# A change to a kernel

A Trainium2 kernel in Tile. Each change is traced through the code before it is run; then its result is given, and at the end why.

## The inputs

From the reference program:

~~~python
D_MODEL = 1024
BATCH = 1
SEQ = 1024
DEPTH = 1
CHUNK = 64
HEAD_DIM = 64
M_HEADS = 4
R_HEADS = 6
W_HEADS = 6
M_WIDTH = M_HEADS * HEAD_DIM
R_WIDTH = R_HEADS * HEAD_DIM
W_WIDTH = W_HEADS * HEAD_DIM
MIX_WIDTH = M_WIDTH + R_WIDTH + W_WIDTH
CONV_WIDTH = 4
W_LORA = 64
A_LORA = 64
G_LORA = 128
D_FF = -(-8 * D_MODEL // (3 * 256)) * 256
M_COLS = 4 * M_WIDTH + 2 * M_HEADS
R_COLS = 4 * R_WIDTH
W_COLS = 3 * W_WIDTH + W_LORA + A_LORA + G_LORA
P_COLS = M_COLS + R_COLS + W_COLS
RMS_EPS = 1e-6
HEAD_LN_EPS = 1e-5
RWKV_LN_EPS = 64e-5
ROPE_BASE = 10000.0
M_INIT = -1e30
kernel_name = "hybrid_mlstm_retention_rwkv7_trunk"
_first_inputs = setup_inputs
_narrow_inputs = setup_inputs
~~~

The reference program's inputs, by name, type and shape:

~~~text
x: float32 [1, 1024, 1024]
w_in: float32 [1, 1024, 3976]
ln1_g: float32 [1, 1024]
ln2_g: float32 [1, 1024]
lnf_g: float32 [1024]
m_conv: float32 [1, 4, 512]
m_b_i: float32 [1, 4]
m_b_f: float32 [1, 4]
m_ln_g: float32 [1, 256]
rw_mu: float32 [1, 1408]
rw_w0: float32 [1, 384]
rw_w_up: float32 [1, 64, 384]
rw_a0: float32 [1, 384]
rw_a_up: float32 [1, 64, 384]
rw_g_up: float32 [1, 128, 384]
rw_k_k: float32 [1, 384]
rw_k_a: float32 [1, 384]
rw_r_k: float32 [1, 384]
rw_ln_g: float32 [1, 384]
rw_ln_b: float32 [1, 384]
w_out: float32 [1, 1024, 1024]
w_gate: float32 [1, 1024, 2816]
w_up: float32 [1, 1024, 2816]
w_down: float32 [1, 2816, 1024]
~~~

## The kernel

This version passes the check below. Parts that the changes do not touch are left out, as marked.

~~~python
import math
from contextlib import ExitStack
import numpy as np
import concourse.bass as bass
import concourse.tile as tile
from concourse import mybir
from concourse._compat import with_exitstack
F32 = mybir.dt.float32
F32R = mybir.dt.float32r
AF = mybir.ActivationFunctionType
ALU = mybir.AluOpType
AX = mybir.AxisListType
PSUM = bass.MemoryType.PSUM
DRAM = bass.MemoryType.DRAM
P = 128
T = 1024
D = 1024
HF = 512
KT = 8
# ... lines 20 to 26 left out
VEC = {}
# ... lines 28 to 35 left out
CST = {}
# ... lines 37 to 45 left out
def trunk_kernel(ctx: ExitStack, tc: tile.TileContext, a: dict, out: bass.AP):
    nc = tc.nc
    V, S, G, PE, SY = nc.vector, nc.scalar, nc.gpsimd, nc.tensor, nc.sync
    const = ctx.enter_context(tc.tile_pool(name="const", bufs=1))
    act = ctx.enter_context(tc.tile_pool(name="act", bufs=4))
    dram = ctx.enter_context(tc.tile_pool(name="dram", bufs=1, space=DRAM))
    wp = ctx.enter_context(tc.tile_pool(name="wp", bufs=2))
    ev = ctx.enter_context(tc.tile_pool(name="ev", bufs=4))
    ps_a = ctx.enter_context(tc.tile_pool(name="ps_a", bufs=2, space=PSUM))
# ... lines 55 to 58 left out
        return ps_a.tile([P, HF], F32, name="acc", tag="acc")
    def misc_tile():
        return ps_m.tile([P, HF], F32, name="misc", tag="misc")
    def chain_tile():
        return ps_c.tile([P, HF], F32, name="chain", tag="chain")
# ... lines 64 to 66 left out
    SY.dma_start(out=vec, in_=a["vec"])
    def vc(name, i=0):
        lo = VEC[name][0] + i
        return vec[:, lo:lo + 1]
    def cc(name):
        lo, hi = CST[name]
        return cst[:, lo:hi]
    def split_hi(hi, src, scale=1.0):
        S.activation(hi, src, AF.Copy, scale=scale)
    def split_lo(lo, src, hi, eng=None):
        (eng or V).tensor_tensor(lo, src, hi.bitcast(F32), ALU.subtract)
    def w_raw(src):
        raw = wp.tile([P, KT, P], F32, name="wraw", tag="wraw")
# ... lines 80 to 98 stand in the diff
            PE.matmul(ps[:, t:t + 1], lhsT=acc[:, t * P:(t + 1) * P], rhs=ones1, start=True, stop=True)
        ms = pool.tile([P, KT], F32, name="ms", tag=f"ms{tag}")
        V.tensor_scalar(ms[:, :ntt], ps[:, :ntt], 1.0 / D, RMS_EPS, ALU.mult, ALU.add)
        G.tensor_tensor(dst[:, :ntt], ms[:, :ntt], neghalf[:, :ntt], ALU.pow)
    def rms_expand(ps, rstd, t0, n):
        for t in range(n):
            PE.matmul(ps[:, t * P:(t + 1) * P], lhsT=rstd[:, t0 + t:t0 + t + 1].broadcast_to([P, P]),
                      rhs=ident, start=True, stop=True)
    two = (0, 1)
    y_dram = [dram.tile([HF, D], F32, name=f"y_dram{h}", tag=f"y_dram{h}") for h in two]
    gate_dram = [dram.tile([KT, P, HF], F32, name=f"gate_dram{h}", tag=f"gate_dram{h}") for h in two]
    add_dram = [dram.tile([3, P, HF], F32, name=f"add_dram{h}", tag=f"add_dram{h}") for h in two]
    mqk_dram = [dram.tile([4, P, HF], F32, name=f"mqk_dram{h}", tag=f"mqk_dram{h}") for h in two]
    rqk_dram = [dram.tile([6, P, HF], F32, name=f"rqk_dram{h}", tag=f"rqk_dram{h}") for h in two]
    v_dram = [dram.tile([HF, 640], F32, name=f"v_dram{h}", tag=f"v_dram{h}") for h in two]
    GT = const.tile([P, 2, KT, 4], F32, name="GT")
    rstd = const.tile([P, KT], F32, name="rstd_x")
    rdec = const.tile([P, KT, 6], F32, name="rdec")
# ... lines 117 to 126 stand in the diff
            return t[:, 0:HF]
        n = int(np.prod(shape[1:]))
        v = t[:shape[0], 0:n]
        if len(shape) == 3:
# ... lines 131 to 137 stand in the diff
    sqa = [tmp(name="sqa") for _ in two]
    cst = const.tile([P, NCST], F32, name="cst")
    for h in range(2):
        sl = slice(h * HF, (h + 1) * HF)
        for k in range(KT):
            xt = etmp(name="xt")
            SY.dma_start(out=xt, in_=a["xT"][:, k, sl])
# ... lines 145 to 149 left out
            else:
                sq = tmp(name="sq")
# ... lines 152 to 171 left out
    up = sb.tile([P, 384], F32, name="up", tag="up")
    SY.dma_start(out=up, in_=a["wa_up"])
    for h in range(2):
        rms_stats(sb, sqa[h], 4, "a", rstd[:, 4 * h:4 * h + 4])
        ps = misc_tile()
        rms_expand(ps, rstd, 4 * h, 4)
# ... lines 178 to 194 stand in the diff
            else:
                G.tensor_copy(p[:, 0:1], carry)
            evict(ps, h, p[:, 1:HF + 1])
            if h == 0:
                G.tensor_copy(carry, p[:, HF:HF + 1])
# ... lines 200 to 211 stand in the diff
        PE.matmul(pa, lhsT=up[64:128, ch], rhs=wa[h][64:128, :], start=True, stop=True)
        th = tmp(name="th")
        S.activation(th, pa, AF.Tanh, scale=0.5, bias=ha0[:, i:i + 1])
        kk = tmp(name="kk")
        S.activation(kk, k, AF.Copy, scale=vc("k_k", i))
        t1 = tmp(name="t1")
        S.activation(t1, kk, AF.Square)
# ... lines 219 to 227 stand in the diff
        pb = misc_tile()
        PE.matmul(pb, lhsT=cc("bones"), rhs=t1, start=True, stop=True)
        V.tensor_tensor(t1, pb, v, ALU.mult)
        S.activation(t1, t1, AF.Identity, bias=vc("ln_b", i))
        SY.dma_start(out=add_dram[h][i], in_=t1)
        pw = misc_tile()
        PE.matmul(pw, lhsT=up[0:64, ch], rhs=wa[h][0:64, :], start=True, stop=True)
        cs = tmp(name="cs")
        S.activation(cs, pw, AF.Tanh, scale=0.5, bias=hw0[:, i:i + 1])
        V.tensor_scalar(cs, cs, 0.5, 0.5, ALU.mult, ALU.add)
        for z in (slice(0, 256), slice(256, 512)):
            V.tensor_tensor_scan(cs[:, z], data0=cc("reset"), data1=cs[:, z], initial=0.0, op0=ALU.mult, op1=ALU.add)
        er = tmp((P, 8, 65), "er")
        G.memset(er[:, :, 0:1], 1.0)
# ... lines 242 to 247 stand in the diff
                PE.matmul(pe[rows_of(q), t * P:(t + 1) * P],
                          lhsT=rn[:, 2 * t + q:2 * t + q + 1].broadcast_to([P, 64]), rhs=ident,
                          start=True, stop=True)
# ... lines 251 to 257 stand in the diff
            V.tensor_tensor(kb[rows, :, q, :], c3(th)[rows], c3(ek)[rows], ALU.mult)
# ... lines 259 to 264 stand in the diff
                pgm = misc_tile()
                g4 = pgm.rearrange("p (c x) -> p c x", c=4)
                for c in range(4):
                    PE.matmul(g4[:, c, :], lhsT=kb[rows, c0 + c, :, :].rearrange("p a t -> p (a t)"),
                              rhs=E[rows, c0 + c, q, 128:256], start=True, stop=True)
                cs4 = slice(c0, c0 + 4)
                msk = cc("mask_k").unsqueeze(1).broadcast_to([P, 4, 64])
                V.tensor_tensor(E[orow, cs4, q, 192:256], g4[rows, :, 0:64], msk[rows], ALU.mult)
                V.tensor_tensor(E[orow, cs4, q, 128:192], g4[orow, :, 0:64], msk[orow], ALU.mult)
                V.tensor_tensor(E[:, cs4, q, 64:128], g4[:, :, 64:128],
                                cc("mask_r").unsqueeze(1).broadcast_to([P, 4, 64]), ALU.mult)
# ... lines 276 to 281 stand in the diff
            for c in range(4):
                PE.transpose(out=pt[:, c * P:(c + 1) * P], in_=kb[:, c0 + c, :, :].rearrange("p a t -> p (a t)"),
                             identity=ident)
            S.copy(out=E[:, c0:c0 + 4, :, 0:64], in_=pt.rearrange("p (c q d) -> p c q d", c=4, q=2))
        X = sb.tile([P, 8, 2, 64], F32, name="X", tag="X", bufs=2)
        pt = misc_tile()
        for t in range(4):
            PE.transpose(out=pt[:, t * P:(t + 1) * P], in_=v[:, t * P:(t + 1) * P], identity=ident)
        p4 = pt.rearrange("p (t q d) -> p t q d", t=4, q=2)
        S.copy(out=X[64:128, 1::2, 0, :], in_=p4[64:128, :, 0, :])
# ... lines 292 to 350 stand in the diff
                if first:
                    st = sb.tile([P, 64], F32, name="st", tag="st", bufs=2)
                    G.memset(st, 0.0)
                    for q in range(2):
                        G.memset(X[rows_of(q), 0, q, :], 0.0)
                chn = chain_tile()
                pm = sb.tile([P, 64], F32, name="pm", tag="pm", bufs=2)
                for q in range(2):
                    PE.matmul(chn[rows_of(1 - q), 0:64], lhsT=E[:, c, q, 128:192], rhs=X[:, c, q, :],
                              start=True, stop=True)
                V.tensor_copy(pm, chn[:, 0:64])
                for q in range(2):
                    PE.matmul(chn[rows_of(q), 64:128], lhsT=E[rows_of(1 - q), c, q, 192:256], rhs=pm[rows_of(1 - q), :],
                              start=True, stop=True)
                S.copy(out=X[0:64, c, 0, :], in_=chn[0:64, 64:128])
                V.tensor_copy(X[64:128, c, 1, :], chn[64:128, 64:128])
                for q in range(2):
# ... lines 368 to 374 stand in the diff
                        V.scalar_tensor_tensor(nX[d, n, q, :], in0=st[d, :], scalar=dl[d, c:c + 1],
                                               in1=chn[d, 128:192], op0=ALU.mult, op1=ALU.add)
                        G.tensor_copy(nst[d, :], nX[d, n, q, :])
                for q in range(2):
                    d, o = rows_of(q), rows_of(1 - q)
                    PE.matmul(chn[o, 192:256], lhsT=E[:, c, q, 64:128], rhs=X[:, c, q, :], start=True, stop=False)
                    PE.matmul(chn[o, 192:256], lhsT=E[d, c, q, 192:256], rhs=st[d, :], start=False, stop=True)
# ... lines 382 to 400 stand in the diff
                pg = att_tile()
                PE.matmul(pg, lhsT=gup[:, i * P:(i + 1) * P], rhs=s, start=True, stop=True)
# ... lines 403 to 417 stand in the diff
                V.scalar_tensor_tensor(cv, in0=p[:, w:w + HF], scalar=vc("conv", 4 * j + w), in1=cv,
                                       op0=ALU.mult, op1=ALU.add)
            th = etmp(name="mth")
            S.activation(th, cv, AF.Tanh, scale=0.5)
# ... lines 422 to 436 stand in the diff
            los += [lo[:, k, :] for k in range(4)]
        for t in range(KT):
            ps = acc_tile()
            o = ps[:, 0:n]
            h, ts = t // 4, slice((t % 4) * P, (t % 4) * P + P)
            for k in range(KT):
                PE.matmul(o, lhsT=xh[h][:, k, ts], rhs=his[k], start=(k == 0), stop=False)
# ... lines 444 to 465 stand in the diff
            S.activation(th, x, AF.Tanh, scale=0.5)
            V.tensor_scalar(th, th, 0.5, 0.5, ALU.mult, ALU.add)
            if j < 2:
                V.tensor_scalar(th, th, vc("m_ln_g", j), None, ALU.mult)
# ... lines 470 to 475 stand in the diff
    def aw_tile(name):
        return at.tile([P, 768], F32, name=name, tag="aw", bufs=2)
    def av_tile(name):
        return at.tile([P, 384], F32, name=name, tag="av", bufs=2)
    def mlstm_gates():
# ... lines 481 to 488 left out
        V.scalar_tensor_tensor(t0, in0=gf, scalar=-1.0, in1=gf, op0=ALU.mult, op1=ALU.min)
        S.activation(t0, t0, AF.Exp)
        S.activation(t0, t0, AF.Ln, bias=1.0)
        V.scalar_tensor_tensor(t0, in0=gf, scalar=0.0, in1=t0, op0=ALU.min, op1=ALU.subtract)
        V.tensor_tensor_scan(gf, data0=ones, data1=t0, initial=0.0, op0=ALU.mult, op1=ALU.add)
        V.tensor_tensor(gg, gi, gf, ALU.subtract)
        V.tensor_tensor_scan(t1, data0=ones, data1=gg, initial=M_INIT, op0=ALU.mult, op1=ALU.max)
        bl_d = dram.tile([2, 32], F32, name="bl_d", tag="bl_d")
        SY.dma_start(out=bl_d[0].unsqueeze(1), in_=t1[:, P - 1:P])
        SY.dma_start(out=bl_d[1].unsqueeze(1), in_=gf[:, P - 1:P])
# ... lines 499 to 505 left out
        SY.dma_start(out=mp_d.rearrange("(c h) -> h c", h=4), in_=mp[:, 0:8])
        mpl = at.tile([32, 1], F32, name="mpl", tag="mpl")
        SY.dma_start(out=mpl, in_=mp_d.unsqueeze(1))
# ... lines 509 to 512 left out
        SY.dma_start(out=g_d, in_=t1)
        V.tensor_tensor(gf, gf, t1, ALU.add)
        S.activation(gf, gf, AF.Exp, scale=-1.0)
        S.activation(gi, t1, AF.Exp, scale=-1.0, bias=mpl)
        S.activation(t0, gg, AF.Exp, bias=ng)
        V.tensor_scalar(t0, t0, 0.125, None, ALU.mult)
        dec = at.tile([32, 1], F32, name="dec", tag="dec")
        S.activation(dec, mpl, AF.Exp, bias=ng)
        d_d = dram.tile([32], F32, name="d_d", tag="d_d")
        SY.dma_start(out=d_d.unsqueeze(1), in_=dec)
# ... lines 523 to 530 left out
        S.copy(out=tok, in_=pt[:, 0:P].rearrange("p (w c h) -> p w c h", w=4, c=8))
# ... lines 532 to 535 left out
    def mlstm_chunk(c):
        h2, sl = chunk_of(c)
        mq = aq_tile("mq")[:, 0:512].rearrange("p (k t) -> p k t", k=4)
        SY.dma_start(out=mq, in_=mqk_dram[h2][:, :, sl].rearrange("k p t -> p k t"))
        MV = av_tile("MV")[:, 0:260].rearrange("p (h d) -> p h d", h=4)
        G.memset(MV[:, :, 64:65], 1.0)
        SY.dma_start(out=MV[:, :, 0:64], in_=v_dram[h2][sl, 0:256].rearrange("p (h d) -> p h d", d=64))
        w = aw_tile("grep")[:, 0:512].rearrange("p (h t) -> p h t", h=4)
        SY.dma_start(out=w, in_=mg["g_d"][4 * c:4 * c + 4, :].unsqueeze(0).broadcast_to([P, 4, P]))
# ... lines 545 to 550 stand in the diff
            rows = rows_of(q)
            pss = att_tile()
# ... lines 553 to 564 left out
            if c:
                V.tensor_tensor(dst, p4[:, 1], mg["iw"][:, c, q::2].unsqueeze(2).broadcast_to([P, 2, 65]), ALU.mult)
                V.tensor_tensor(dst, dst, p4[:, 0], ALU.add)
# ... lines 568 to 570 left out
        V.scalar_tensor_tensor(dn, in0=hh[:, :, 64], scalar=-1.0, in1=hh[:, :, 64], op0=ALU.mult, op1=ALU.max)
        V.tensor_tensor(dn, dn, mg["emr"][:, c, :], ALU.max)
# ... lines 573 to 578 stand in the diff
        for p in range(2):
            PE.transpose(out=pk[:, p * P:(p + 1) * P], in_=mq[:, 2 + p, :], identity=ident)
        ks = at.tile([P, 384], F32, name="mks", tag="ak")[:, 0:256].rearrange("p (h d) -> p h d", d=64)
        V.tensor_tensor(ks, pk[:, 0:256].rearrange("p (h d) -> p h d", d=64),
                        mg["sw"][:, c, :].unsqueeze(2).broadcast_to([P, 4, 64]), ALU.mult)
        pc = att_tile()
        p3 = pc[:, 0:130].rearrange("p (a e) -> p a e", a=2)
        for p in range(2):
            for q in range(2):
                PE.matmul(p3[rows_of(q), p, :], lhsT=ks[:, 2 * p + q, :], rhs=MV[:, 2 * p + q, :], start=True, stop=True)
        nw = at.tile([P, 2, 65], F32, name="CS", tag="CS", bufs=2)
        if c == 0:
            S.copy(out=nw, in_=p3)
        else:
            for p in range(2):
# ... lines 594 to 599 stand in the diff
        rs = aw_tile("rs")[:, 0:768].rearrange("p (k t) -> p k t", k=6)
        rot = at.tile([P, 2, P], F32, name="rot", tag="rot")
        SY.dma_start(out=rot, in_=a["rot"][:, :, c * P:(c + 1) * P])
        src = rqk_dram[h2][:, :, sl].rearrange("k p t -> p k t")
        SY.dma_start(out=rq, in_=src)
        for b in range(4):
            SY.dma_start(out=rs[b * 32:(b + 1) * 32], in_=src[(b ^ 1) * 32:(b ^ 1) * 32 + 32])
        RV = av_tile("RV")
        SY.dma_start(out=RV, in_=v_dram[h2][sl, 256:640])
# ... lines 609 to 614 stand in the diff
            rows = rows_of(q)
            pss = att_tile()
            for p in range(3):
                PE.matmul(pss[:, p * P:(p + 1) * P], lhsT=rq[rows, 3 + p, :], rhs=rq[rows, p, :], start=True, stop=True)
            V.tensor_tensor(sw[:, q], pss[:, 0:384].rearrange("p (a j) -> p a j", a=3),
                            cc("tri").unsqueeze(1).broadcast_to([P, 3, P]), ALU.mult)
            po = att_tile()
            p3 = po[:, 0:192].rearrange("p (a e) -> p a e", a=3)
            for p in range(3):
                hd = 2 * p + q
                PE.matmul(p3[:, p, :], lhsT=sw[:, q, p, :], rhs=RV[:, hd * 64:hd * 64 + 64], start=True, stop=(c == 0))
                if c:
# ... lines 627 to 632 stand in the diff
        for p in range(3):
            PE.transpose(out=pk[:, p * P:(p + 1) * P], in_=rq[:, 3 + p, :], identity=ident)
        ks = at.tile([P, 384], F32, name="rks", tag="ak")
        S.copy(out=ks, in_=pk[:, 0:384])
        pr = att_tile()
        p3 = pr[:, 0:192].rearrange("p (a e) -> p a e", a=3)
        for p in range(3):
            for q in range(2):
                hd = slice((2 * p + q) * 64, (2 * p + q) * 64 + 64)
                PE.matmul(p3[rows_of(q), p, :], lhsT=ks[:, hd], rhs=RV[:, hd], start=True, stop=True)
        nw = at.tile([P, 3, 64], F32, name="RR", tag="RR", bufs=2)
        if c:
            V.tensor_tensor(nw, p3, RR["t"], ALU.add)
            G.tensor_tensor(nw, nw, cc("cdec").unsqueeze(2).broadcast_to([P, 3, 64]), ALU.mult)
# ... lines 647 to 652 stand in the diff
        SY.dma_start(out=add, in_=add_dram[h2][:, :, sl].rearrange("k p t -> p k t"))
        for j in range(2):
            y = tmp((P, 8, 64), "y")
            SY.dma_start(out=y, in_=y_dram[h2][sl, j * HF:(j + 1) * HF].rearrange("p (h d) -> p h d", d=64))
            gate = etmp(name="gate").rearrange("p (k t) -> p k t", k=4)
            SY.dma_start(out=gate, in_=gate_dram[h2][4 * j:4 * j + 4, :, sl].rearrange("k p t -> p k t"))
            mean = at.tile([P, 8], F32, name="mean", tag="mean", bufs=2)
            V.tensor_reduce(mean, y, AX.X, ALU.add)
            V.tensor_scalar(mean, mean, 1.0 / 64, None, ALU.mult)
            V.tensor_tensor(y, y, mean.unsqueeze(2).broadcast_to([P, 8, 64]), ALU.subtract)
            sq = tmp((P, 8, 64), "ysq")
            S.activation(sq, y, AF.Square)
            var = at.tile([P, 8], F32, name="var", tag="var", bufs=2)
            V.tensor_reduce(var, sq, AX.X, ALU.add)
            V.scalar_tensor_tensor(var, in0=var, scalar=1.0 / 64, in1=cc("eps")[:, 8 * j:8 * j + 8], op0=ALU.mult, op1=ALU.add)
            G.tensor_tensor(var, var, neghalf[:, 0:8], ALU.pow)
            V.tensor_tensor(y, y, var.unsqueeze(2).broadcast_to([P, 8, 64]), ALU.mult)
            pt = att_tile()
            for k in range(4):
                PE.transpose(out=pt[:, k * P:(k + 1) * P], in_=y[:, 2 * k:2 * k + 2, :].rearrange("p a d -> p (a d)"), identity=ident)
            p3 = pt.rearrange("p (k t) -> p k t", k=4)
            yt = tmp((P, 4, P), "yt")
            if j == 0:
                V.tensor_tensor(yt, p3, gate, ALU.mult)
            else:
                V.tensor_tensor(yt[:, 0, :], p3[:, 0], gate[:, 0, :], ALU.mult)
                for i in range(3):
                    V.scalar_tensor_tensor(yt[:, 1 + i, :], in0=p3[:, 1 + i], scalar=vc("ln_g", i), in1=add[:, i, :],
                                           op0=ALU.mult, op1=ALU.add)
                G.tensor_tensor(yt[:, 1:4, :], yt[:, 1:4, :], gate[:, 1:4, :], ALU.mult)
# ... lines 683 to 748 stand in the diff
        for f0 in range(0, FT, GRP):
            ah, al, dh, dl = [], [], [], []
            for f in range(f0, f0 + GRP):
                wg = load_w(a["w_gate"][f])
                wu = load_w(a["w_up"][f])
                a_h = sb.tile([P, 2, HF], F32R, name="a_h", tag="a_h", bufs=4)
                a_l = sb.tile([P, 2, HF], F32R, name="a_l", tag="a_l", bufs=4)
# ... lines 756 to 773 left out
            for h in range(2):
                for d in range(KT):
                    ps = chain_tile()
# ... lines 777 to 781 left out
        for h in range(2):
            sqa = sb.tile([P, HF], F32, name="sqa3", tag="sqa3", bufs=1)
            for k in range(KT):
                if k == 0:
                    S.activation(sqa, x2[h][:, k, :], AF.Square)
                else:
                    sq = etmp(name="sq3")
                    S.activation(sq, x2[h][:, k, :], AF.Square)
                    V.tensor_tensor(sqa, sqa, sq, ALU.add)
            rs = sb.tile([P, 4], F32, name="rsc", tag="rsc")
            rms_stats(sb, sqa, 4, "c", rs)
            pr = misc_tile()
# ... lines 794 to 798 left out
def _constants():
    f = np.float32
    c = np.zeros((P, NCST), f)
    def put(name, val):
        lo, hi = CST[name]
# ... lines 804 to 822 left out
    rot = np.stack([np.concatenate([cos] * 4), np.concatenate([-sin, sin, -sin, sin])], axis=1)
    return c, np.ascontiguousarray(rot, f)
def _layout(inp):
# ... lines 826 to 829 left out
    def tiles(cols):
        return w[:, cols].reshape(KT, P, -1).transpose(1, 0, 2)
    mo, ro, wo = 0, 1032, 2568
# ... lines 833 to 835 left out
    cm += [range(ro + i * P, ro + (i + 1) * P) for i in range(6)]
# ... lines 837 to 843 stand in the diff
    ar["w_out"] = np.ascontiguousarray(g["w_out"][0].reshape(KT, P, KT, P).transpose(2, 1, 0, 3))
    for n in ("w_gate", "w_up"):
        ar[n] = np.ascontiguousarray(g[n][0].reshape(KT, P, FT, P).transpose(2, 1, 0, 3))
    ar["w_down"] = np.ascontiguousarray(g["w_down"][0].reshape(FT, P, KT, P))
    vec = np.zeros((P, NVEC), np.float32)
    def put(name, val):
        lo, hi = VEC[name]
        vec[:, lo:hi] = val
    col = lambda v: v.reshape(-1, P).T
# ... lines 853 to 880 left out
~~~

## The check

Each version is built for the chip and then run in the instruction-level simulator with its race detector on. The run must end, and the outputs must be finite and agree with the reference within bounds. A version can fail by a data race, a semaphore race, a deadlock, NaN or inf, wrong values, a read of memory that it has not written, or a refusal by the build. The simulator fills memory that was never written with NaN and refuses most reads of bytes that still belong to an earlier tile. Tile gives a tile its slot at its first write; tiles of one tag take their slots in the order in which the code first writes them, while other ready work may be reordered; a deadlock over slots is found when the kernel is built.

## Change 1, to the kernel above

~~~diff
--- before.py
+++ after.py
@@ -80,19 +80,44 @@
         SY.dma_start(out=raw, in_=src)
         return raw
     def w_split(raw, eng=None):
-        hi = wp.tile([P, 1056], F32R, name="whi", tag="whi")[:, 0:1024].rearrange("p (k c) -> p k c", k=KT)
-        lo = wp.tile([P, 1056], F32R, name="wlo", tag="wlo")[:, 0:1024].rearrange("p (k c) -> p k c", k=KT)
+        hi = wp.tile([P, 1024], F32R, name="whi", tag="whi").rearrange("p (k c) -> p k c", k=KT)
+        lo = wp.tile([P, 1024], F32R, name="wlo", tag="wlo").rearrange("p (k c) -> p k c", k=KT)
         for ks in (slice(0, 4), slice(4, 8)):
             split_hi(hi[:, ks], raw[:, ks])
             split_lo(lo[:, ks], raw[:, ks], hi[:, ks], eng)
         return hi, lo
     def load_w(src, eng=None):
         return w_split(w_raw(src), eng)
-    def three(ps, hi, lo, xh, xl):
-        for k in range(KT):
+    def three(ps, hi, lo, xh, xl, ks=range(KT)):
+        for k in ks:
             PE.matmul(ps, lhsT=hi[:, k, :], rhs=xh[:, k, :], start=(k == 0), stop=False)
             PE.matmul(ps, lhsT=hi[:, k, :], rhs=xl[:, k, :], start=False, stop=False)
             PE.matmul(ps, lhsT=lo[:, k, :], rhs=xh[:, k, :], start=False, stop=(k == KT - 1))
+    clock, events = [0.0], {}
+    def signal(name, after=0.0):
+        events[name] = clock[0] + after
+    def weave(gens, sharing):
+        live = [[0.0, None, g] for g in gens + sharing]
+        holder = None
+        while live:
+            ready = [math.inf if (holder and s is not holder and s[2] in sharing) else
+                     max(s[0], events.get(s[1], math.inf)) if s[1] else s[0] for s in live]
+            clock[0] = max(clock[0], min(ready))
+            s = next(s for s, r in zip(live, ready) if r <= clock[0])
+            got = next(s[2], None)
+            if s is holder:
+                holder = None
+            if got is None:
+                live.remove(s)
+            elif isinstance(got, str):
+                s[0], s[1] = clock[0], got
+            else:
+                clock[0] += got[0]
+                s[0], s[1] = clock[0] + got[1], None
+                if len(got) == 3:
+                    holder = s
+    HALVES = (range(0, 2), range(2, 4), range(4, 6), range(6, 8))
+    PART = 6 * 0.214
     def rms_stats(pool, acc, ntt, tag, dst):
         ps = misc_tile()
         for t in range(ntt):
@@ -117,10 +142,12 @@
     RS = const.tile([P, T], F32, name="RS")
     def rows_of(q):
         return slice(q * 64, (q + 1) * 64)
+    big = ctx.enter_context(tc.tile_pool(name="big", bufs=2))
     ph1 = ctx.enter_context(ExitStack())
     sb = ph1.enter_context(tc.tile_pool(name="sb", bufs=1, reuse_waits="tile"))
     at = ph1.enter_context(tc.tile_pool(name="at", bufs=1, reuse_waits="tile"))
     NT = 10
+    CHAIN, INV, ATT, LN = 3.2, 0.35, 1.5, 2.0
     def tmp(shape=None, name="t"):
         t = sb.tile([P, 520], F32, name=name, tag="t", bufs=NT)
         if shape is None:
@@ -131,7 +158,7 @@
             v = v.rearrange("p (a b) -> p a b", b=shape[2])
         return v
     def etmp(n=HF, name="e"):
-        return ev.tile([P, 520], F32, name=name, tag="ev")[:, 0:n]
+        return ev.tile([P, 516], F32, name=name, tag="ev")[:, 0:n]
     xh = [act.tile([P, KT, HF], F32R, name="act", tag="act") for _ in two]
     xl = [act.tile([P, KT, HF], F32R, name="act", tag="act") for _ in two]
     raw0 = w_raw(a["w_cm"][0])
@@ -178,17 +205,21 @@
         S.copy(out=RS[:, h * HF:(h + 1) * HF], in_=ps)
     G.tensor_tensor(rdec, rstd.unsqueeze(2).broadcast_to([P, KT, 6]), cc("kdec").unsqueeze(1).broadcast_to([P, KT, 6]),
                     ALU.mult)
-    def proj(idx):
+    def proj(idx, done):
         hi, lo = first_w if idx == 0 else load_w(a["w_cm"][idx], G)
         for h in range(2):
             ps = acc_tile()
-            three(ps, hi, lo, xh[h], xl[h])
-            yield h, ps
+            for ks in HALVES:
+                three(ps, hi, lo, xh[h], xl[h], ks)
+                if ks.stop < KT:
+                    yield PART, 0.0, True
+            done(h, ps)
+            yield (PART, 0.0, True) if h == 0 else (PART, 0.0)
     def evict(ps, h, dst):
         V.tensor_tensor(dst, ps, RS[:, h * HF:(h + 1) * HF], ALU.mult)
-    def shift_mix(idx, alloc_p, alloc_m):
+    def shift_mix(idx, alloc_p, alloc_m, done):
         carry = sb.tile([P, 1], F32, name="carry", tag="carry", bufs=2)
-        for h, ps in proj(idx):
+        def mix(h, ps):
             p = alloc_p()
             if h == 0:
                 G.memset(p[:, 0:1], 0.0)
@@ -200,12 +231,33 @@
             m = alloc_m()
             S.activation(m, p[:, 1:HF + 1], AF.Copy, scale=omu[:, idx:idx + 1])
             V.scalar_tensor_tensor(m, in0=p[:, 0:HF], scalar=vc("mu", idx), in1=m, op0=ALU.mult, op1=ALU.add)
-            yield h, m
+            done(h, m)
+        yield from proj(idx, mix)
     wa = []
-    for h, m in shift_mix(0, lambda: tmp((P, HF + 1), "rp"), lambda: sb.tile([P, HF], F32, name="wa", tag="wa", bufs=2)):
+    def take_wa(h, m):
         S.activation(m[0:64, :], m[0:64, :], AF.Tanh)
         wa.append(m)
+    rkv = {}
+    def rwkv_proj():
+        yield from shift_mix(0, lambda: tmp((P, HF + 1), "rp"), lambda: sb.tile([P, HF], F32, name="wa", tag="wa", bufs=2), take_wa)
+        for i in range(3):
+            if i:
+                yield f"taken{i - 1}"
+            for n, j in (("r", 2), ("k", 5), ("v", 8)):
+                def take(h, m):
+                    rkv[n, i, h] = m
+                    if n == "v":
+                        signal(f"rkv{i}{h}", 1.5)
+                yield from shift_mix(j + i, lambda: tmp((P, HF + 1), "rp"), tmp, take)
     c3 = lambda z: z.rearrange("p (c t) -> p c t", t=64)
+    hv, hv_E = {}, {}
+    def rwkv_prep():
+        for i in range(3):
+            for h in range(2):
+                yield f"rkv{i}{h}"
+                if i:
+                    yield f"chain{i - 1}{h}"
+                yield from rwkv_half(i, h, *(rkv[n, i, h] for n in "rkv"))
     def rwkv_half(i, h, r, k, v):
         ch = slice(i * P, (i + 1) * P)
         pa = misc_tile()
@@ -219,9 +271,10 @@
         pn = misc_tile()
         for t in range(4):
             PE.matmul(pn[:, 2 * t:2 * t + 2], lhsT=t1[:, t * P:(t + 1) * P], rhs=cc("ind"), start=True, stop=True)
-        rn = sb.tile([P, 8], F32, name="rn", tag="rn", bufs=2)
+        rn = sb.tile([P, 8], F32, name="rn", tag="rn")
         V.tensor_scalar(rn, pn[:, 0:8], 1e-24, None, ALU.max)
         G.tensor_tensor(rn, rn, neghalf[:, 0:8], ALU.pow)
+        yield 0.8, 0.0
         S.activation(t1, th, AF.Identity, scale=hka[:, i:i + 1], bias=oka[:, i:i + 1])
         V.tensor_tensor(k, k, t1, ALU.mult)
         V.scalar_tensor_tensor(t1, in0=r, scalar=vc("r_k", i), in1=k, op0=ALU.mult, op1=ALU.mult)
@@ -242,6 +295,9 @@
         S.activation(er[:, :, 1:65], c3(cs), AF.Exp, scale=-EDEC)
         ek = cs
         S.activation(ek, cs, AF.Exp, scale=EDEC)
+        if h:
+            signal(f"taken{i}", 3.0)
+        yield 1.7, 4.0
         pe = misc_tile()
         for t in range(4):
             for q in range(2):
@@ -251,7 +307,7 @@
         V.tensor_tensor(kk, kk, pe, ALU.mult)
         V.tensor_scalar(th, th, -0.5, -0.5, ALU.mult, ALU.add)
         V.tensor_tensor(th, th, kk, ALU.mult)
-        E = sb.tile([P, 8, 2, 256], F32, name="E", tag="E", bufs=2)
+        E = big.tile([P, 8, 2, 256], F32, name="E", tag="E")
         kb = sb.tile([P, 8, 2, 64], F32, name="kb", tag="kb")
         for q in range(2):
             rows = rows_of(q)
@@ -259,6 +315,7 @@
             V.tensor_tensor(kb[rows, :, 1 - q, :], c3(k)[rows], c3(ek)[rows], ALU.mult)
             V.tensor_tensor(E[rows, :, q, 128:192], c3(kk)[rows], er[rows, :, 0:64], ALU.mult)
             V.tensor_tensor(E[rows, :, q, 192:256], c3(r)[rows], er[rows, :, 1:65], ALU.mult)
+        yield 0.9, 4.5
         for q in range(2):
             rows, orow = rows_of(q), rows_of(1 - q)
             for c0 in range(0, 8, 4):
@@ -276,6 +333,9 @@
         dl = sb.tile([P, 8], F32, name="dl", tag="dl", bufs=3)
         G.tensor_copy(dl, er[:, :, 64])
         inv = rwkv_inverse_issue(i, h, E)
+        hv_E[i, h] = E, inv
+        signal(f"ab{i}{h}", 3.0)
+        yield 3.6, 3.0
         V.tensor_tensor(kb, kb, er[:, :, 64:65].unsqueeze(3).broadcast_to([P, 8, 2, 64]), ALU.mult)
         for c0 in range(0, 8, 4):
             pt = misc_tile()
@@ -292,59 +352,76 @@
         S.copy(out=X[0:64, 0::2, 1, :], in_=p4[0:64, :, 1, :])
         V.tensor_copy(X[64:128, 0::2, 0, :], p4[0:64, :, 0, :])
         V.tensor_copy(X[0:64, 1::2, 1, :], p4[64:128, :, 1, :])
-        return dict(E=E, X=X, dl=dl, inv=inv)
+        hv[i, h] = dict(E=E, X=X, dl=dl)
+        signal(f"prep{i}{h}", 1.0)
+        yield 2.7, 1.0
     blk = lambda q, b: slice((1 - q) * 64 + b * 32, (1 - q) * 64 + b * 32 + 32)
     col = lambda b: slice(192 + b * 32, 224 + b * 32)
+    lane = lambda g: slice(32 * g, 32 * g + 32)
     def rwkv_inverse_issue(i, h, E):
         ab_d = dram.tile([2, 2, 8, 32, 32], F32, name="ab_d", tag=f"ab_d{i}{h}")
         for q in range(2):
             for b in range(2):
                 SY.dma_start(out=ab_d[b, q].rearrange("c s t -> s c t"), in_=E[blk(q, b), :, q, col(b)])
-        MN = sb.tile([64, 32, 32], F32, name="MN", tag="MN", bufs=1)
-        R = sb.tile([64, 16, 32], F32, name="R", tag="inv", bufs=2)
-        for g in range(2):
-            SY.dma_start(out=MN[32 * g:32 * g + 32], in_=ab_d.rearrange("b q c s t -> (b q c) s t"))
-        return MN, R
-    def rwkv_inverse(i, h, E, inv):
-        MN, R = inv
-        rt = sb.tile([64, 128], F32, name="rtmp", tag="rtmp")
-        for g in range(2):
-            G.tensor_copy(R[32 * g:32 * g + 32], MN[32 * g:32 * g + 32, g::2, :])
-        for u in range(1, 31):
-            n, w = (u + 1) // 2, 31 - u
-            tv = rt[:, 0:n * w].rearrange("p (s t) -> p s t", t=w)
-            V.tensor_tensor(tv, R[:, 0:n, u:u + 1].broadcast_to([64, n, w]),
-                            MN[:, u:u + 1, u + 1:32].broadcast_to([64, n, w]), ALU.mult)
-            V.tensor_tensor(R[:, 0:n, u + 1:32], R[:, 0:n, u + 1:32], tv, ALU.add)
-        r_d = dram.tile([2, 2, 8, 32, 32], F32, name="r_d", tag=f"r_d{i}{h}")
-        rf = R.rearrange("p s t -> p (s t)")
-        for g in range(2):
-            G.memset(rf[32 * g:32 * g + 32, g::34], 1.0)
-            SY.dma_start(out=r_d.rearrange("b q c (j g) t -> g (b q c) j t", g=2)[g], in_=R[32 * g:32 * g + 32])
-        tq = sb.tile([P, HF], F32, name="tq", tag="inv", bufs=2)
-        T11, Q = (tq[:, z:z + 256].rearrange("p (c t) -> p c t", c=8) for z in (0, 256))
-        pq, pr = misc_tile(), misc_tile()
-        q3, r3 = (z.rearrange("p (c t) -> p c t", c=16) for z in (pq, pr))
-        for q in range(2):
-            for b in range(2):
-                SY.dma_start(out=E[blk(q, b), :, q, col(b)], in_=r_d[b, q].rearrange("c s t -> s c t"))
-            V.transpose(out=T11[blk(q, 0)], in_=E[blk(q, 0), :, q, col(0)])
-        for c in range(8):
-            for q in range(2):
-                PE.matmul(q3[blk(q, 1), c, :], lhsT=E[blk(q, 0), c, q, col(1)], rhs=T11[blk(q, 0), c, :],
-                          start=True, stop=True)
-        for q in range(2):
-            S.copy(out=Q[blk(q, 1)], in_=q3[blk(q, 1), 0:8])
-        for c in range(8):
-            for q in range(2):
-                PE.matmul(r3[blk(q, 0), c, :], lhsT=Q[blk(q, 1), c, :], rhs=E[blk(q, 1), c, q, col(1)],
-                          start=True, stop=True)
-        for q in range(2):
-            S.copy(out=E[blk(q, 0), :, q, col(1)], in_=r3[blk(q, 0), 0:8])
-    def rwkv_chain(i, hv):
+        return ab_d
+    def rwkv_inverse():
+        for i in range(3):
+            for h in range(2):
+                yield f"ab{i}{h}"
+                E, ab_d = hv_E[i, h]
+                MN = sb.tile([P, 32, 32], F32, name="MN", tag="MN")
+                R = sb.tile([P, 8, 32], F32, name="R", tag="R")
+                rt = sb.tile([P, 72], F32, name="rtmp", tag="rtmp")
+                for g in range(4):
+                    SY.dma_start(out=MN[lane(g)], in_=ab_d.rearrange("b q c s t -> (b q c) s t"))
+                for g in range(4):
+                    G.tensor_copy(R[lane(g)], MN[lane(g), g::4, :])
+                yield 0.0, 4.0
+                for u in range(1, 31):
+                    n, w = (u + 3) // 4, 31 - u
+                    tv = rt[:, 0:n * w].rearrange("p (s t) -> p s t", t=w)
+                    V.tensor_tensor(tv, R[:, 0:n, u:u + 1].broadcast_to([P, n, w]),
+                                    MN[:, u:u + 1, u + 1:32].broadcast_to([P, n, w]), ALU.mult)
+                    V.tensor_tensor(R[:, 0:n, u + 1:32], R[:, 0:n, u + 1:32], tv, ALU.add)
+                    yield 0.0, INV
+                r_d = dram.tile([2, 2, 8, 32, 32], F32, name="r_d", tag=f"r_d{i}{h}")
+                rf = R.rearrange("p s t -> p (s t)")
+                for g in range(4):
+                    G.memset(rf[lane(g), g::36], 1.0)
+                    SY.dma_start(out=r_d.rearrange("b q c (j g) t -> g (b q c) j t", g=4)[g], in_=R[lane(g)])
+                tq = sb.tile([P, HF], F32, name="tq", tag="inv", bufs=2)
+                T11, Q = (tq[:, z:z + 256].rearrange("p (c t) -> p c t", c=8) for z in (0, 256))
+                for q in range(2):
+                    for b in range(2):
+                        SY.dma_start(out=E[blk(q, b), :, q, col(b)], in_=r_d[b, q].rearrange("c s t -> s c t"))
+                yield 0.0, 7.0
+                for q in range(2):
+                    V.transpose(out=T11[blk(q, 0)], in_=E[blk(q, 0), :, q, col(0)])
+                pqr = misc_tile()
+                q3, r3 = (pqr[:, z:z + 256].rearrange("p (c t) -> p c t", c=8) for z in (0, 256))
+                for c in range(8):
+                    for q in range(2):
+                        PE.matmul(q3[blk(q, 1), c, :], lhsT=E[blk(q, 0), c, q, col(1)], rhs=T11[blk(q, 0), c, :],
+                                  start=True, stop=True)
+                for q in range(2):
+                    S.copy(out=Q[blk(q, 1)], in_=q3[blk(q, 1)])
+                for c in range(8):
+                    for q in range(2):
+                        PE.matmul(r3[blk(q, 0), c, :], lhsT=Q[blk(q, 1), c, :], rhs=E[blk(q, 1), c, q, col(1)],
+                                  start=True, stop=True)
+                for q in range(2):
+                    S.copy(out=E[blk(q, 0), :, q, col(1)], in_=r3[blk(q, 0)])
+                signal(f"inv{i}{h}", 2.5)
+                yield 2.0, 1.0
+    def rwkv_chain():
+        for i in range(3):
+            yield from rwkv_chain_pair(i)
+    def rwkv_chain_pair(i):
         st = None
         for h in range(2):
-            E, X, dl = (hv[h][n] for n in ("E", "X", "dl"))
+            yield f"inv{i}{h}"
+            yield f"prep{i}1"
+            E, X, dl = (hv[i, h][n] for n in ("E", "X", "dl"))
             yw = sb.tile([P, 8, 64], F32, name="yw", tag="inv", bufs=2)
             for c in range(8):
                 first, last = h == 0 and c == 0, h == 1 and c == 7
@@ -368,7 +445,7 @@
                     if not last:
                         PE.matmul(chn[rows_of(q), 128:192], lhsT=E[:, c, q, 0:64], rhs=X[:, c, q, :], start=True, stop=True)
                 if not last:
-                    nX, n = (X, c + 1) if c < 7 else (hv[1]["X"], 0)
+                    nX, n = (X, c + 1) if c < 7 else (hv[i, 1]["X"], 0)
                     nst = sb.tile([P, 64], F32, name="st", tag="st", bufs=2)
                     for q in range(2):
                         d = rows_of(q)
@@ -382,19 +459,15 @@
                 S.copy(out=yw[:, c, :], in_=chn[:, 192:256])
                 if not last:
                     st = nst
+                yield 0.7, CHAIN
+            signal(f"chain{i}{h}", 1.0)
             for q in range(2):
                 cl = 640 + (2 * i + q) * 64
                 SY.dma_start(out=y_dram[h][:, cl:cl + 64].rearrange("(c t) d -> t c d", t=64), in_=yw[rows_of(1 - q)])
-    def rwkv_pair(i):
-        rkv = [[m for _, m in shift_mix(j + i, lambda: tmp((P, HF + 1), "rp"), tmp)] for j in (2, 5, 8)]
-        hv = [rwkv_half(i, h, *(z[h] for z in rkv)) for h in range(2)]
-        for h in range(2):
-            rwkv_inverse(i, h, hv[h]["E"], hv[h]["inv"])
-        rwkv_chain(i, hv)
     def rwkv_gate():
         gup = at.tile([P, 384], F32, name="gup", tag="ak")
         SY.dma_start(out=gup, in_=a["g_up"])
-        for h, s in shift_mix(1, lambda: etmp(HF + 1, "gp"), lambda: etmp(name="sgl")):
+        def take(h, s):
             S.activation(s, s, AF.Tanh, scale=0.5)
             V.tensor_scalar(s, s, 0.5, 0.5, ALU.mult, ALU.add)
             for i in range(3):
@@ -403,15 +476,19 @@
                 g = etmp(name="g")
                 S.copy(out=g, in_=pg)
                 SY.dma_start(out=gate_dram[h][5 + i], in_=g)
+        yield from shift_mix(1, lambda: etmp(HF + 1, "gp"), lambda: etmp(name="sgl"), take)
+        yield 5.0, 0.0
     def mlstm_proj(j):
-        prev = None
-        for h, ps in proj(11 + j):
+        carry = sb.tile([P, 3], F32, name="carry3", tag="carry3", bufs=2)
+        def conv(h, ps):
             p = etmp(HF + 3, "mp")
             if h == 0:
                 G.memset(p[:, 0:3], 0.0)
             else:
-                G.tensor_copy(p[:, 0:3], prev[:, HF:HF + 3])
+                G.tensor_copy(p[:, 0:3], carry)
             evict(ps, h, p[:, 3:HF + 3])
+            if h == 0:
+                G.tensor_copy(carry, p[:, HF:HF + 3])
             cv = etmp(name="cv")
             S.activation(cv, p[:, 3:HF + 3], AF.Copy, scale=vc("conv", 4 * j + 3))
             for w in range(3):
@@ -422,15 +499,15 @@
             V.tensor_scalar(th, th, 0.5, 0.5, ALU.mult, ALU.add)
             V.tensor_tensor(th, th, cv, ALU.mult)
             SY.dma_start(out=mqk_dram[h][j], in_=th)
-            prev = p
+        yield from proj(11 + j, conv)
     def v_proj(g):
-        n, c0 = ((264, 0), (256, 264), (128, 520))[g]
+        n, c0 = (256, 256, 136)[g], 256 * g
         his, los = [], []
         for k0 in (0, 4):
             raw = wp.tile([P, 4, n], F32, name="vraw", tag="wraw")
             SY.dma_start(out=raw, in_=a["w_tm"][:, k0:k0 + 4, c0:c0 + n])
-            hi = wp.tile([P, 1056], F32R, name="vhi", tag="whi")[:, 0:4 * n].rearrange("p (k c) -> p k c", k=4)
-            lo = wp.tile([P, 1056], F32R, name="vlo", tag="wlo")[:, 0:4 * n].rearrange("p (k c) -> p k c", k=4)
+            hi = wp.tile([P, 1024], F32R, name="vhi", tag="whi")[:, 0:4 * n].rearrange("p (k c) -> p k c", k=4)
+            lo = wp.tile([P, 1024], F32R, name="vlo", tag="wlo")[:, 0:4 * n].rearrange("p (k c) -> p k c", k=4)
             split_hi(hi, raw)
             split_lo(lo, raw, hi, G)
             his += [hi[:, k, :] for k in range(4)]
@@ -444,22 +521,25 @@
                 PE.matmul(o, lhsT=xh[h][:, k, ts], rhs=los[k], start=False, stop=False)
                 PE.matmul(o, lhsT=xl[h][:, k, ts], rhs=his[k], start=False, stop=(k == KT - 1))
             vt = etmp(n, "vt")
+            m = n // 64 * 64
             if g == 0:
                 S.activation(vt, o, AF.Copy, scale=rstd[:, t:t + 1])
-                G.tensor_copy(GT[:, :, t, :], vt[:, 256:264].rearrange("p (w h) -> p w h", h=4))
-                SY.dma_start(out=v_dram[h][ts, 0:256], in_=vt[:, 0:256])
             else:
                 nh, h0 = n // 64, 4 * (g - 1)
-                V.tensor_tensor(vt.rearrange("p (h d) -> p h d", d=64), o.rearrange("p (h d) -> p h d", d=64),
+                V.tensor_tensor(vt[:, 0:m].rearrange("p (h d) -> p h d", d=64), o[:, 0:m].rearrange("p (h d) -> p h d", d=64),
                                 rdec[:, t, h0:h0 + nh].unsqueeze(2).broadcast_to([P, nh, 64]), ALU.mult)
-                SY.dma_start(out=v_dram[h][ts, 256 * g:256 * g + n], in_=vt)
+            if g == 2:
+                S.activation(GT[:, :, t, :], o[:, 128:136].rearrange("p (w h) -> p w h", h=4), AF.Copy, scale=rstd[:, t:t + 1])
+            SY.dma_start(out=v_dram[h][ts, 256 * g:256 * g + m], in_=vt[:, 0:m])
+            yield (24 * 0.42e-3 * n, 0.0, True) if t < KT - 1 else (24 * 0.42e-3 * n, 0.0)
     def ret_proj(j):
-        for h, ps in proj(15 + j):
+        def take(h, ps):
             x = etmp(name="rx")
             evict(ps, h, x)
             SY.dma_start(out=rqk_dram[h][j], in_=x)
+        yield from proj(15 + j, take)
     def gate_proj(j):
-        for h, ps in proj(21 + j):
+        def take(h, ps):
             x = etmp(name="gx")
             evict(ps, h, x)
             th = etmp(name="gth")
@@ -470,6 +550,7 @@
             else:
                 V.tensor_tensor(th, th, x, ALU.mult)
             SY.dma_start(out=gate_dram[h][j], in_=th)
+        yield from proj(21 + j, take)
     mg = {}
     def aq_tile(name):
         return at.tile([P, 768], F32, name=name, tag="aq", bufs=2)
@@ -545,6 +626,7 @@
         G.tensor_tensor(w, w, cc("causal").unsqueeze(1).broadcast_to([P, 4, P]), ALU.add)
         for h in range(4):
             S.activation(w[:, h, :], w[:, h, :], AF.Exp, scale=-1.0, bias=mg["gs"][:, c, h:h + 1])
+        yield 0.0, 4.0
         hh = at.tile([P, 384], F32, name="hh", tag="ay")[:, 0:260].rearrange("p (h d) -> p h d", h=4)
         y = hh[:, :, 0:64]
         for q in range(2):
@@ -573,6 +655,7 @@
         V.reciprocal(dn, dn)
         V.tensor_tensor(y, y, dn.unsqueeze(2).broadcast_to([P, 4, 64]), ALU.mult)
         SY.dma_start(out=y_dram[h2][sl, 0:256].rearrange("p (h d) -> p h d", d=64), in_=y)
+        yield 2.0, 0.0
         if c == KT - 1:
             return
         pk = att_tile()
@@ -594,6 +677,7 @@
                 V.scalar_tensor_tensor(nw[:, p, :], in0=CS["t"][:, p, :], scalar=mg["decr"][:, c, p:p + 1],
                                        in1=p3[:, p, :], op0=ALU.mult, op1=ALU.add)
         CS["t"] = nw
+        yield 0.8, ATT
     def ret_chunk(c):
         h2, sl = chunk_of(c)
         rq = aq_tile("rq")[:, 0:768].rearrange("p (k t) -> p k t", k=6)
@@ -609,6 +693,7 @@
         G.tensor_tensor(rs, rs, rot[:, 1:2, :].broadcast_to([P, 6, P]), ALU.mult)
         V.tensor_tensor(rq, rq, rot[:, 0:1, :].broadcast_to([P, 6, P]), ALU.mult)
         V.tensor_tensor(rq, rq, rs, ALU.add)
+        yield 0.0, 5.0
         sw = aw_tile("rsw")[:, 0:768].rearrange("p (q a t) -> p q a t", q=2, a=3)
         y = at.tile([P, 6, 64], F32, name="ry", tag="ay")
         for q in range(2):
@@ -627,6 +712,7 @@
                     PE.matmul(p3[:, p, :], lhsT=rq[rows, p, :], rhs=RR["t"][rows, p, :], start=False, stop=True)
             V.tensor_tensor(y[:, q::2, :], p3, cc("qdec")[:, q::2].unsqueeze(2).broadcast_to([P, 3, 64]), ALU.mult)
         SY.dma_start(out=y_dram[h2][sl, 256:640], in_=y.rearrange("p h d -> p (h d)"))
+        yield 3.3, 0.0
         if c == KT - 1:
             return
         pk = att_tile()
@@ -647,6 +733,7 @@
         else:
             V.tensor_tensor(nw, p3, cc("cdec").unsqueeze(2).broadcast_to([P, 3, 64]), ALU.mult)
         RR["t"] = nw
+        yield 1.1, ATT
     def head_norms(t, yh, yl):
         h2, sl = chunk_of(t)
         add = av_tile("add").rearrange("p (k t) -> p k t", k=3)
@@ -683,66 +770,77 @@
             ks = slice(4 * j, 4 * j + 4)
             split_hi(yh[:, ks, sl], yt)
             split_lo(yl[:, ks, sl], yt, yh[:, ks, sl])
-    rwkv_pair(0)
-    v_proj(0)
-    mlstm_proj(0)
-    rwkv_pair(1)
-    mlstm_proj(1)
-    mlstm_proj(2)
-    mlstm_proj(3)
-    rwkv_pair(2)
-    rwkv_gate()
-    mlstm_gates()
-    for t in range(KT):
-        mlstm_chunk(t)
-    v_proj(1)
-    v_proj(2)
-    for j in (0, 3, 1, 4, 2, 5):
-        ret_proj(j)
-    for t in range(KT):
-        ret_chunk(t)
-    for j in range(5):
-        gate_proj(j)
-    yT = []
-    for h in range(2):
-        yT.append([act.tile([P, KT, HF], F32R, name="act", tag="act") for _ in two])
-        for t in range(4):
-            head_norms(4 * h + t, *yT[h])
-    ph1.close()
-    h2h, h2l = [], []
-    x2p = ctx.enter_context(tc.tile_pool(name="x2p", bufs=1, reuse_waits="tile"))
-    x2 = [x2p.tile([P, KT, HF], F32, name=f"x2_{h}", tag=f"x2_{h}") for h in range(2)]
-    with ExitStack() as ph2b:
-        sb = ph2b.enter_context(tc.tile_pool(name="sb2b", bufs=1, reuse_waits="tile"))
+            yield 0.9, LN
+    yT, x2, h2h, h2l = [], [], [], []
+    def norms():
         for h in range(2):
+            yield f"chain2{h}"
+            for n in ("mlstm", "ret"):
+                yield f"{n}{h}"
+            yield "projected"
+            yT.append([act.tile([P, KT, HF], F32R, name="act", tag="act") for _ in two])
+            for t in range(4):
+                yield from head_norms(4 * h + t, *yT[h])
+            signal(f"normed{h}", 2.0)
+    def out_proj():
+        for h in range(2):
+            yield f"normed{h}"
             yh, yl = yT[h]
-            SY.dma_start(out=x2[h], in_=a["xT"][:, :, h * HF:(h + 1) * HF])
+            x = big.tile([P, KT, HF], F32, name=f"x2_{h}", tag="E")
+            x2.append(x)
+            SY.dma_start(out=x, in_=a["xT"][:, :, h * HF:(h + 1) * HF])
+            sqa = tmp(name="sqa2")
             for d in range(KT):
                 hi, lo = load_w(a["w_out"][d])
                 ps = acc_tile()
-                three(ps, hi, lo, yh, yl)
-                V.tensor_tensor(x2[h][:, d, :], x2[h][:, d, :], ps, ALU.add)
-            sqa = sb.tile([P, HF], F32, name="sqa2", tag="sqa2")
-            for k in range(KT):
-                if k == 0:
-                    S.activation(sqa, x2[h][:, k, :], AF.Square)
+                for ks in HALVES:
+                    three(ps, hi, lo, yh, yl, ks)
+                    yield (PART, 0.0, True) if ks.stop < KT else (PART, 0.0)
+                V.tensor_tensor(x[:, d, :], x[:, d, :], ps, ALU.add)
+                if d == 0:
+                    S.activation(sqa, x[:, d, :], AF.Square)
                 else:
-                    sq = sb.tile([P, HF], F32, name="sq2", tag="sq2", bufs=2)
-                    S.activation(sq, x2[h][:, k, :], AF.Square)
-                    V.tensor_tensor(sqa, sqa, sq, ALU.add)
-            rs = sb.tile([P, 4], F32, name="rsb", tag="rsb")
+                    sq = tmp(name="sq2")
+                    S.activation(sq, x[:, d, :], AF.Square)
+                    G.tensor_tensor(sqa, sqa, sq, ALU.add)
+            rs = sb.tile([P, 4], F32, name="rsb", tag="rsb", bufs=2)
             rms_stats(sb, sqa, 4, "b", rs)
             pr = misc_tile()
             rms_expand(pr, rs, 0, 4)
             hh_ = act.tile([P, KT, HF], F32R, name="act", tag="act")
             hl_ = act.tile([P, KT, HF], F32R, name="act", tag="act")
-            for k in range(KT):
-                t = sb.tile([P, HF], F32, name="h2t", tag="sq2", bufs=2)
-                V.scalar_tensor_tensor(t, in0=x2[h][:, k, :], scalar=vc("ln2_g", k), in1=pr, op0=ALU.mult, op1=ALU.mult)
-                split_hi(hh_[:, k, :], t)
-                split_lo(hl_[:, k, :], t, hh_[:, k, :])
             h2h.append(hh_)
             h2l.append(hl_)
+            for k in range(KT):
+                z = tmp(name="h2t")
+                V.scalar_tensor_tensor(z, in0=x[:, k, :], scalar=vc("ln2_g", k), in1=pr, op0=ALU.mult, op1=ALU.mult)
+                split_hi(hh_[:, k, :], z)
+                split_lo(hl_[:, k, :], z, hh_[:, k, :])
+    def fillers():
+        yield from v_proj(0)
+        yield from v_proj(2)
+        for j in range(4):
+            yield from mlstm_proj(j)
+        mlstm_gates()
+        signal("qkv_m", 12.0)
+        yield from v_proj(1)
+        for j in (0, 3, 1, 4, 2, 5):
+            yield from ret_proj(j)
+        signal("qkv_r", 5.0)
+        yield from rwkv_gate()
+        for j in range(5):
+            yield from gate_proj(j)
+        signal("projected", 5.0)
+    def attention():
+        for name, start, chunk in (("mlstm", "qkv_m", mlstm_chunk), ("ret", "qkv_r", ret_chunk)):
+            yield start
+            for t in range(KT):
+                yield from chunk(t)
+                if t % 4 == 3:
+                    signal(f"{name}{t // 4}", 3.0)
+    weave([rwkv_chain(), rwkv_inverse(), rwkv_prep(), norms(), attention()],
+          [rwkv_proj(), out_proj(), fillers()])
+    ph1.close()
     with ExitStack() as ph3:
         sb = ph3.enter_context(tc.tile_pool(name="sb3", bufs=2, reuse_waits="tile"))
         GRP = 2
@@ -837,7 +935,7 @@
     cm += [range(mo + 768 + i * P, mo + 768 + (i + 1) * P) for i in range(2)]
     cm += [range(ro + 1152 + i * P, ro + 1152 + (i + 1) * P) for i in range(3)]
     ar["w_cm"] = np.ascontiguousarray(np.stack([tiles(np.array(c)) for c in cm]))
-    tm = np.concatenate([np.arange(512, 768), np.arange(1024, 1032), np.arange(ro + 768, ro + 1152)])
+    tm = np.concatenate([np.arange(512, 768), np.arange(ro + 768, ro + 1152), np.arange(1024, 1032)])
     ar["w_tm"] = np.ascontiguousarray(tiles(tm))
     ar["wa_up"] = np.ascontiguousarray(np.concatenate([g["rw_w_up"][0], g["rw_a_up"][0]], axis=0))
     ar["g_up"] = np.ascontiguousarray(g["rw_g_up"][0])
~~~

### Trace

1. Hunks in order.
   - `whi`/`wlo` 1056→1024 columns; `three` gains `ks`; new `weave`, `signal`.
   - Pool `big` (bufs=2) opens before `ph1`; `ev` 520→516.
   - `proj`, `shift_mix` become generators with callbacks; `rwkv_proj`, `rwkv_prep` added.
   - `rn` bufs 2→1; `E` moves to `big`.
   - Inverse: 4 lane groups on 128 partitions, `MN` [P,32,32], `R` own tag, `rtmp` 72, one misc bank `pqr`.
   - Chain is a generator using `hv[i,h]`.
   - `carry3` replaces `prev`; `v_proj` widths 256/256/136; GT columns move last in `tm`.
   - Yields in the mlstm, retention and norm chunks.
   - `x2` goes into `big` tag "E"; `out_proj` uses `tmp` slots.
   - One `weave` replaces the serial calls.

2. `v_proj` columns. c0 = 0, 256, 512 and n = 256, 256, 136, ending at 648 = 256+384+8, the length of `tm`. For g=2, m = 136//64*64 = 128, nh=2, h0=4: `v_dram` columns 512:640, heads 4 and 5. GT takes `o[:, 128:136]`, the last 8 columns, `np.arange(1024, 1032)`. The write is [P,2,4] on both sides. ScalarE may read PSUM. 4*256 = 1024 fits `whi`. `fillers` runs `v_proj(2)` before `mlstm_gates()`, so GT is written first. Closed.

3. `carry3`. At h=0, `p` has 515 columns, within 516; `p[:, HF:HF+3]` are its last three, what `prev` gave. `G.tensor_copy` touches SBUF only.

4. Inverse arithmetic. Lane g holds s = 4j+g, from `MN[lane(g), g::4, :]`, 8 rows. Step u needs every s<u, so j up to ceil(u/4) = `(u + 3) // 4`. At u=1, n=1, w=30. At u=13, n=4, w=18, giving 72, exactly `rtmp`. At u=17, 5*14 = 70; at u=30, 8*1 = 8. Extra rows with s≥u read R[s,u], an entry at or below the diagonal. The earlier grouping already touched s=u; this one reaches s=u+2. The mask is a left-out constant, but the operation inverts a triangular block whose lower part it makes zero, so these rows add zero. The diagonal (j, 4j+g) is at 32j+4j+g = 36j+g, matching `g::36`; for g=3 the last is 255, inside 256. The write-back `(j g)` with g=4 gives s=4j+g. Closed.

5. One bank for q3 and r3. Both halves use `start=True, stop=True`, so clearing has_written bits harms no open sum. ScalarE reading q3 for q=1 could meet PE writing r3 for q=0 in one bank. The Tile framework serializes a same-bank pair of two engines within a tensor, while the Trainium skill's PSUM page requires it only by bank × quadrant ("PSUM — Partial Sum Buffer"). Closed.

6. `weave` order. Does any consumer emit before its producer? Chain waits `inv{i}{h}` and `prep{i}1`; `hv[i, h]` is set before `signal(f"prep...")`. It reads `hv[i, 1]["X"]` only after `prep{i}1`. The inverse takes `hv_E` set before `ab{i}{h}`. Norms wait `chain2h`, `mlstm`, `ret`, `projected`; the `y_dram` DMAs follow the chain signal with no yield between. Event cycles: `taken0` comes from half(0,1), which needs `rkv01` only; half(1,0) needs `chain00`, which needs `prep01`. No cycle. The holder rule keeps `acc`, `carry`, `whi` with one sharing generator; the final two-element yield of `proj` frees it before `taken` is awaited.

7. Tag "E", 2 slots. E(1,0) comes after `chain00`, E(1,1) after `chain01`; x2_0 after `normed0`, hence after chain20; x2_1 after chain21. Each is 16384 bytes. `big` outlives `ph1`. Closed.

8. Tag "t", 10 slots. Six m tiles are live, plus th, kk, cs, er = 10 once t1 has gone to `add_dram`. Now v(h=1) may be emitted while half(0,0) is under way: r0,r1,k0,k1,v0,th,kk,cs,er make 9, its rp 10, its m an 11th. Does m wait for ever? The rest of half(0,0) allocates no "t" tile, so th and kk are released by the E build independently of m. Closed. The proj of pair 1 behind half(0,1) is the same case. At the end only sqa2, sq2, h2t, y, ysq, yt share the tag, and only sqa2 spans yields.

9. Tag "inv", 2 slots: tq and yw. yw_00 follows tq(0,0) and possibly tq(0,1), neither needing the chain. tq(1,0) needs E(1,0), coded after chain00. Closed. `X` (2) and `dl` (3) follow the same gating. "act": yT comes after `projected`; hh_ takes slots as yT or x tiles end.

10. Tag "ak", one slot: `gup`, `mks`, `rks`. `gup` lives across the yields of `rwkv_gate`. If `rks` were emitted before the last `pg` matmul, `pr` would wait on rks, rks on gup, and `pg`, a later att tile, on pr: a slot deadlock. Does the weave emit that? `qkv_r` is signalled at clock c with +5. Fillers emit parts at c, 1.28, 2.57, 3.85; attention starts near 5.14 and yields 5.0, so at about 10.14. The last `pg` is emitted at the start of the eighth part, near 8.99. `rks` comes after a further 3.3. A chain step adds 0.7 at most once per 3.9, so 8.99 becomes about 9.7, still under the bound measured from attention's start. Only an advance of `rwkv_prep` (up to 3.6) inside that window would reverse it.

11. Is prep active then? Own filler work before the gate is 20.6+11+41+20.6+61.6 = 155; rwkv_proj adds 103, prep 58, attention 22, chain and inverse about 35: roughly c = 375. Prep of (2,1) follows chain11, estimated near 326 to 350. Close, but after it by this estimate. The eight mlstm chunks, about 10 each, end well before `qkv_r`.

12. Other tags. "av" has 2 slots: MV or RV over a yield, plus `add`, which also spans one. "ev": gate tiles stay in one segment. misc and att tiles never span a yield. `rsb` bufs=2 is enough.

13. Space. Added: R 1024, carry3, rsb and ms 160 bytes. Removed: whi/wlo 512, wraw 256, rtmp 224, rn 32. About even; E moves without growth. The total cannot be formed, but growth is near zero.

14. Weighing. The arithmetic, event order and most slots close. The riskiest access is `gup` in the single "ak" slot; it closes if `yield 0.0, 5.0` in `ret_chunk` holds `rks` behind the last `pg`, which hangs on an estimate of the prep timing. The forecast is a pass, with a deadlock at build as the likeliest alternative.

Verdict before the run: it passes the check (chance of passing: 75 in 100).

### Result

The version deadlocked.

~~~text
DeadlockException: Deadlock detected!
Tile RV_5348 (needed by I-5349, InstDMACopy from kernel.py::692) is waiting for a slot of tag 'av' of pool 'at' (bufs=2); all of that tag's slots are held by RV_4914, RV_5127.
Tile rks_5043 (needed by I-5044, InstTensorCopy from kernel.py::722) is waiting for a slot of tag 'ak' of pool 'at' (bufs=1); all of that tag's slots are held by gup_4809.
Tile whi_5667 (needed by I-5669, InstActivation from kernel.py::75) is waiting for a slot of tag 'whi' (without tag= or offset=, a tile's tag is its name) of pool 'wp' (bufs=2); all of that tag's slots are held by whi_5295, whi_5504.
Tile rq_5488 (needed by I-5492, InstDMACopy from kernel.py::688) is waiting for a slot of tag 'aq' of pool 'at' (bufs=2); all of that tag's slots are held by rq_5118, rq_5339.
Tile rot_5490 (needed by I-5491, InstDMACopy from kernel.py::686) is waiting for a slot of tag 'rot' (without tag= or offset=, a tile's tag is its name) of pool 'at' (bufs=1); all of that tag's slots are held by rot_5341.
Tile wraw_6173 (needed by I-6174, InstDMACopy from kernel.py::80) is waiting for a slot of tag 'wraw' (without tag= or offset=, a tile's tag is its name) of pool 'wp' (bufs=2); all of that tag's slots are held by wraw_5665, wraw_5944.
Tile acc_5376 (needed by I-5377, InstMatmult from kernel.py::93) is waiting for a slot of tag 'acc' (without tag= or offset=, a tile's tag is its name) of pool 'ps_a' (bufs=2); all of that tag's slots are held by acc_5088, acc_5301.
If the tiles on a line above must be live at the same time, raise bufs= for their tag or give some of them another tag.
  line 975, in kernel: with tile.TileContext(nc) as tc:
~~~

## Trying a fix

This is the slot deadlock of step 10: `rks_5043` waits for the one "ak" slot, held by `gup_4809` across the yields of `rwkv_gate`. The weave did emit that order. `gup` should be loaded and used inside one `take`, independent of the clock.

~~~diff
--- before.py
+++ after.py
@@ -466,7 +466,7 @@
                 SY.dma_start(out=y_dram[h][:, cl:cl + 64].rearrange("(c t) d -> t c d", t=64), in_=yw[rows_of(1 - q)])
     def rwkv_gate():
-        gup = at.tile([P, 384], F32, name="gup", tag="ak")
-        SY.dma_start(out=gup, in_=a["g_up"])
         def take(h, s):
+            gup = at.tile([P, 384], F32, name="gup", tag="ak")
+            SY.dma_start(out=gup, in_=a["g_up"])
             S.activation(s, s, AF.Tanh, scale=0.5)
             V.tensor_scalar(s, s, 0.5, 0.5, ALU.mult, ALU.add)
~~~

`take` contains no yield, so each `gup` has its last matmul coded before another "ak" tile can be written; `mks` and `rks` already keep to one segment. No bytes are added, since the slot stays shared; `g_up` is read twice. The other woven tags seem to close. What remains is a fault beyond scheduling that the deadlock hid, in the new inverse or in a left-out line. Chance of passing: 82 in 100.

The patched version passed the check.

The run confirms that loading `gup` inside `take` removes the deadlock, and that the rest of the change passes this check; it tests no other hunk alone, and the patched version was not run on a chip. The patch cures the fault with no extra event. It gives up the single load: `g_up` is read once per half, and each load shares the "ak" slot with the attention tiles. The message also offers a second slot or another tag; neither was run.

## Why change 1 failed

By the check's text and the message, a slot is given at first write, in code order within a tag, and stays held until the tile's last reader. With one slot, the next tile of the tag waits for all readers of the tile before it. A reader coded after that next tile is safe only if it does not in turn wait for it. A `pg` coded after `rks` does wait, by step 10's cycle, since its tile comes after `pr` among the att tiles. The message does not print that edge, and `att_tile` is among the left-out lines. Before the change, `rwkv_gate()` ran to its end before `mlstm_gates()` and every attention chunk, so the serial calls kept `gup` apart from `mks` and `rks`.

On a chip. The build stops while the instructions are being ordered, so no program exists and nothing reaches a chip.

The trace in hindsight. Step 10 found the exact pair and wrote out the cycle, then closed it on a schedule estimate. By its own figures the last `pg` falls at about 9.7 against a bound of about 10.14. It claimed that "Only an advance of `rwkv_prep`" could reverse the order. The inverse also advances the clock, by `yield 2.0, 1.0`, which exceeds that margin of 0.44. The step also added a single 0.7 for the chain, while "once per 3.9" allows more than one chain step before the last `pg`, and the time set by `qkv_r` does not move with them. The "further 3.3" adds no margin either: it moves the shared clock, and `attention` stands before `fillers` in `live`.

Step 11 then excluded prep with rough totals and called the result "Close"; it never placed the inverse. Which stage moved the clock in this run is not shown.

The printed code was enough to keep the suspicion open: `bufs` is 1 on tag "ak", `gup` stays live across the parts of a projection, and no event makes `ret_chunk` wait for the gate. The delays order the two only through the shared clock, which the other streams move as well. Step 14 should have ranked this fault above a pass. The patched version passes with no change to "av" or the other tags in the message, so those lines were downstream of this one.

To carry over. When serial stages become woven generators, check each tile that stays live across a yield against the slots of its tag. Keep its first write and last reader within one segment, or require an event that keeps the other users of the tag out until the last reader is emitted, or give the tag enough slots, or show that the remaining readers can run without the tile that waits. A margin of estimated clock time shows none of these.
